# A change to a kernel

A Trainium2 kernel in raw Bass. Each change is traced through the code before it is run; then its result is given, and at the end why.

## The inputs

From the reference program:

~~~python
D_MODEL = 1024
BATCH = 1
SEQ = 256
DEPTH = 2
CHUNK = 64
Q_BLOCK = 128
HEAD_DIM = 64
EPS = 1e-6
NEG_INF = -1e30
A_HEADS = 8
A_KV_HEADS = 2
A_GROUP = A_HEADS // A_KV_HEADS
A_WINDOW = 128
A_WIN_CHUNKS = A_WINDOW // CHUNK
B_HEADS = 8
IDX_HEADS = 8
IDX_DIM = 32
TOPK_MAX = 256
C_HEADS = 8
C_Q_LORA = 384
C_KV_LORA = 256
C_NOPE = 64
C_ROPE = 32
C_V = 64
ROPE_BASE = 10000.0
NUM_BUCKETS = 32
MAX_DISTANCE = 128
N_BRANCH = 3
BRANCH_W = A_HEADS * HEAD_DIM
XA_HEADS = 4
XA_HEAD_DIM = D_MODEL // XA_HEADS
N_MEM = 256
D_FF = 3584
N_EXPERTS = 8
TOP_K_EXPERTS = 2
IN_SPLITS = (A_HEADS * HEAD_DIM, A_KV_HEADS * HEAD_DIM, A_KV_HEADS * HEAD_DIM,
             B_HEADS * HEAD_DIM, HEAD_DIM, HEAD_DIM,
             IDX_HEADS * IDX_DIM, IDX_DIM, IDX_HEADS,
             C_Q_LORA, C_KV_LORA, C_ROPE,
             N_BRANCH * D_MODEL)
IN_COLS = sum(IN_SPLITS)
kernel_name = "chunk_causal_hybrid_gated_mixers_moe"
~~~

## The kernel

This version passes the check below. Parts that the changes do not touch are left out, as marked.

~~~python
from contextlib import ExitStack, contextmanager
import numpy as np
import concourse.bass as bass
from concourse import mybir
F32 = mybir.dt.float32
F32R = mybir.dt.float32r
I32 = mybir.dt.int32
ALU = mybir.AluOpType
ACT = mybir.ActivationFunctionType
AX = mybir.AxisListType
P = 128
S = 256
NT = S // P
D = 1024
# ... lines 15 to 27 left out
E = 8
# ... lines 29 to 40 left out
C_IDENT, C_IOTA, C_TRI, C_ONES = 0, 128, 256, 384
C_COS, C_SIN, C_FLIP, N_CONST = 512, 544, 576, 704
# ... lines 43 to 66 left out
        self.total, self.steps, self.per_trip = {}, {}, {}
        self.total.update({(b, reader): 0 for b in range(8) for reader in ("act", "dve")})
        self.length, self.names = {}, {}
        self.loop, self.i, self.pair = None, None, None
# ... lines 71 to 73 left out
        self.total[s] = 0
        self.names[s] = name
        return s
    def mark(self, sem, *step, by=1):
        self.total[sem] += by
        self.last = (self.names[sem], self.total[sem], self.loop)
        if step:
            self.steps[step] = self.last
        return by
# ... lines 83 to 86 left out
        return (self.pair if self.names[sem] in self.by_pair else self.i) * per_trip + value if per_trip else value
    def at(self, *step):
        if self.known is None:
            return 1
        name, value, loop = self.known[0][step]
        if loop is None or loop != self.loop:
            return value
        return (self.pair if name in self.by_pair else self.i) * self.known[1][(loop, name)] + value
    @contextmanager
    def perhaps(self):
        after = dict(self.total)
        yield
        self.total = after
# ... lines 100 to 112 left out
        before = dict(self.total)
# ... lines 114 to 125 left out
        before = dict(self.total)
# ... lines 127 to 210 left out
def trunk(nc, a, out, consts, onehot, known):
    with ExitStack() as ctx:
        tally = Tally(nc, ctx, known)
        mark, same, now, at, previous, final = tally.mark, tally.same, tally.now, tally.at, tally.previous, tally.final
# ... lines 215 to 235 left out
        cst = place("cst", [P, N_CONST])
        lora_gain = place("lora_gain", [P, C_QL + C_KVL])
        stats = place("stats", [P, 96])
# ... lines 239 to 271 left out
        gate = place("gate", [P, NT, D], offset=region + 64 * K1 + 512)
# ... lines 273 to 276 left out
        y_junk = place("y_junk", [P, NT, D], offset=biasA_at + 8 * K1)
# ... lines 278 to 292 left out
        pick = place("pick", [P, NT, 2 * P], F32R, offset=region + 16 * K1)
        scatter = place("scatter", [P, NT, P], F32R, offset=region + 18 * K1)
        y_hi = place("y_hi", [P, D], F32R, offset=region + 19 * K1)
        h_hi = [place(f"h_hi{t}", [P, D], F32R, offset=region + (23, 60)[t] * K1) for t in range(NT)]
        h_lo = place("h_lo", [P, NT, D], F32R, offset=h_at)
        y_lo = place("y_lo", [P, D], F32R, offset=region + 56 * K1)
# ... lines 299 to 305 left out
        tab = place("tab", [P, 2, E + 2, 4], offset=region + 27 * K1)
        cur = place("cur", [P, 2, 4], offset=region + 27 * K1 + 512)
        gate_back = place("gate_back", [P, 2], offset=region + 27 * K1 + 576)
# ... lines 309 to 320 left out
        bank_full = [sem(f"bank{b}_full") for b in range(8)]
        act_freed = [sem(f"bank{b}_freed_by_act") for b in range(8)]
        dve_freed = [sem(f"bank{b}_freed_by_dve") for b in range(8)]
# ... lines 324 to 329 left out
        expert_step = sem("expert_step")
        gather_full = sem("gather_full")
        gather_high = sem("gather_high")
        gather_low = sem("gather_low")
# ... lines 334 to 336 left out
        high_ready = sem("high_ready")
# ... lines 338 to 348 left out
        norm_ready = sem("norm_ready")
# ... lines 350 to 361 left out
        squares_ready = sem("squares_ready")
        table_loaded = sem("table_loaded")
        top_ready = sem("top_ready")
        vector_step = sem("vector_step")
        y_high = sem("y_high")
        x_loaded = [sem(f"x{q}_loaded") for q in range(2)]
        ident_loaded = sem("ident_loaded")
# ... lines 369 to 373 left out
        bank = [ctx.enter_context(nc.psum_tensor(f"bank{b}", [P, 512], F32)) for b in range(8)]
        ident = cst[:, C_IDENT:C_IDENT + P]
        def heads(ap, n):
            return ap.rearrange("p (h k) -> p h k", h=n)
        def load_unit(sp, n, src, size, l_base=None, m=None):
            slot = n % RAW_SLOTS
            if n >= RAW_SLOTS:
                if m is None:
                    sp.wait_ge(low_ready, last_piece[n - RAW_SLOTS] + 1)
                else:
                    sp.wait_ge(low_ready, now(low_ready, l_base + 2 * (m - RAW_SLOTS) + 2))
            sp.dma_start(raw[:, slot, 0:size].rearrange("p (k n) -> p k n", k=src.shape[1]), src).then_inc(
# ... lines 386 to 393 left out
        class Splitter:
            def __init__(self, eng, high):
                self.eng, self.high, self.next = eng, high, 0
            def one(self, p, unit, off, size):
# ... lines 398 to 405 left out
                else:
                    self.eng.wait_ge(high_ready, now(high_ready, p + 1))
                    self.eng.tensor_tensor(wlo[:, ps, 0:size], src, whi[:, ps, 0:size].bitcast(F32),
                                           ALU.subtract).then_inc(low_ready, mark(low_ready, "low", p))
# ... lines 410 to 439 left out
        FIN_COLS = {"experts": 72, "experts2": 78}
# ... lines 441 to 490 left out
        def fill(pe, b, reader):
            if tally.total[b, "act"]:
                pe.wait_ge(act_freed[b], now(act_freed[b], tally.total[b, "act"]))
            if tally.total[b, "dve"]:
                pe.wait_ge(dve_freed[b], now(dve_freed[b], tally.total[b, "dve"]))
            tally.total[b, reader] += 1
        MIXERS = {
# ... lines 498 to 502 left out
        def half_sq(l, q, t):
            c = HALF_SQ + 4 * l + 2 * q + t
            return stats[:, c:c + 1]
        def dense_pe(pe, turn_rest, turn_next):
# ... lines 507 to 513 left out
            def piece(p, jobs, half=None, hidden=None):
# ... lines 515 to 533 left out
                pe.wait_ge(low_ready, at("low", p))
# ... lines 535 to 574 left out
            pe.wait_ge(expert_step, at("dense", "zero"))
# ... lines 576 to 583 left out
        def dense_act(act, sp_):
# ... lines 585 to 587 left out
            def silu(g, free):
                act.wait_ge(piece_used, at(g, "G"))
# ... lines 590 to 636 left out
        def dense_out(dve, c):
            dve.wait_ge(piece_used, at("dense", "out", c))
            cs = slice(512 * c, 512 * c + 512)
            for t in range(NT):
                b = 4 + 2 * t + c
                dve.tensor_tensor(x[:, t, cs], bank[b][:, :], x[:, t, cs], ALU.add).then_inc(
# ... lines 643 to 649 stand in the diff
                pe.wait_ge(high_copied, at("h_hi", t))
            for n_ in (0, 2):
                if which == "next":
                    for b in GATHER[n_:n_ + 2]:
                        j = 3 if b in (0, 2) else 2
                        if b < 2:
# ... lines 656 to 684 stand in the diff
            l, u0, p0, trips, rnd = MIXERS[g]
            for b in GATHER:
                if tally.total[b, "act"]:
# ... lines 688 to 702 stand in the diff
                    p = p0 + q[0]
                    q[0] += 1
                    pe.wait_ge(high_ready, at("high", p))
                    hi, lo = acts
# ... lines 707 to 710 left out
                    pe.wait_ge(low_ready, at("low", p))
# ... lines 712 to 717 left out
                def columns(name, j, first=0, last=None):
                    b0 = 0 if name == "G" else 2
                    width = BLOCKS[j][1]
                    if first == 0:
                        for c in range(width // 512):
# ... lines 723 to 728 stand in the diff
                            parts = [(per * i + c, b0, per * i + c == 0, per * i + c == KD - 1) for c in range(per)]
                        piece((xg_hi, xg_lo), parts, False)
                    same(g, name, j)
                def down(j, first=0, last=None):
                    parts = hid_parts(j)
                    n = 4 * len(parts)
                    if j == 0 and first == 0:
                        fill(pe, 4, "dve")
                        fill(pe, 5, "dve")
# ... lines 738 to 743 left out
                def turn_hidden(j):
                    for c, (b, col, k) in enumerate(hid_parts(j)):
                        pe.wait_ge(dve_freed[2 + c], at(g, "act", j, c))
                        fill(pe, b, "dve")
                        for i in range(4):
                            ins = pe.transpose(bank[b][:, i * P:(i + 1) * P], hidw[:, j % 2, col + i * P:col + (i + 1) * P], ident)
                        ins.then_inc(bank_full[b], mark(bank_full[b], g, "hid", j, c))
                N = len(BLOCKS)
                for j in range(N):
                    columns("G", j)
# ... lines 754 to 756 left out
                    else:
                        back_pe(pe, g, "previous", 0)
                        fill(pe, 5, "act")
                        for t in range(NT):
                            ins = pe.transpose(bank[5][:, t * P:(t + 1) * P], pick[:, t, 0:P].bitcast(F32), ident)
                        ins.then_inc(bank_full[5], mark(bank_full[5], g, "scatter"))
                        columns("U", j, last=4)
                        back_pe(pe, g, "previous", 1)
                        columns("U", j, first=4)
                    if j == N - 1:
                        down(j - 1, last=2)
                        turn_hidden(j)
                        with pe.If(second > 0):
                            gather_pe(pe, g, "next")
                        down(j - 1, first=2)
                    elif j:
# ... lines 773 to 786 stand in the diff
                for n_, b in enumerate(GATHER):
                    act.wait_ge(gather_full, at(g, "gather", which, n_))
                    act.activation(xg_hi[:, 2 * n_:2 * n_ + 2], heads(bank[b][:, :], 2),
                                   ACT.Copy).then_inc(gather_high, mark(gather_high, "hi", g, "gather", which, n_))
# ... lines 791 to 794 left out
            def take_y(which, full):
                for nb in range(2):
                    act.wait_ge(full[nb][0], full[nb][1])
                    act.activation(y_hi[:, 512 * nb:512 * nb + 512], bank[4 + nb][:, :], ACT.Copy).then_inc(
                        y_high, mark(y_high, g, "y high", nb, which))
# ... lines 800 to 802 left out
            with tally.pairs(act, g, trips) as (expert, second):
# ... lines 804 to 813 left out
                def silu(j):
                    act.wait_ge(piece_used, at(g, "G", j))
# ... lines 816 to 823 left out
                act.wait_ge(bank_full[BACK[1][1]], at(g, "back", "previous", 1, 1))
                act.wait_ge(bank_full[5], at(g, "scatter"))
                act.activation(scatter[:, :, :], heads(bank[5][:, 0:2 * P], 2),
# ... lines 827 to 839 left out
                with act.If(second > 0):
                    high_gathered("next")
                with act.If(second < 1):
                    move_second()
                pieces(7)
            take_y("last", [(bank_full[4], final(g, "out0")), (piece_used, final(g, "out1"))])
# ... lines 846 to 860 stand in the diff
                    dve.wait_ge(gather_high, at("hi", g, "gather", which, n_))
                    dve.tensor_tensor(xg_lo[:, 2 * n_:2 * n_ + 2], heads(bank[b][:, :], 2), xg_hi[:, 2 * n_:2 * n_ + 2].bitcast(F32),
                                      ALU.subtract).then_inc(gather_low, mark(gather_low, g, "gathered", which, n_))
            def take_y(which):
                for nb in range(2):
                    dve.wait_ge(y_high, at(g, "y high", nb, which))
                    cs = slice(512 * nb, 512 * nb + 512)
                    dve.tensor_tensor(y_lo[:, cs], bank[4 + nb][:, :], y_hi[:, cs].bitcast(F32), ALU.subtract).then_inc(
# ... lines 869 to 885 stand in the diff
                def pieces(n):
                    for _ in range(n):
                        sp_.one(p0 + q[0], u0 + q[0] // 2, PIECE * (q[0] % 2), PIECE)
                        q[0] += 1
# ... lines 890 to 894 left out
                def act_times_up(j):
                    dve.wait_ge(piece_used, at(g, "U", j))
                    for c in range(BLOCKS[j][1] // 512):
                        cs = slice(512 * c, 512 * c + 512)
                        dve.wait_ge(act_freed[c], at(g, "silu", j, c))
                        dve.tensor_tensor(hidw[:, j % 2, cs], hidw[:, j % 2, cs], bank[2 + c][:, :], ALU.mult).then_inc(
# ... lines 901 to 910 left out
                dve.wait_ge(bank_full[5], at(g, "scatter"))
                find_row("next", tab[:, rnd, bass.ds(e + 1, 2), :])
                for t in range(NT):
                    for side in range(2):
                        pieces(1)
                        find_places("next", t, side)
# ... lines 917 to 933 left out
                with dve.If(second > 0):
                    low_gathered("next")
                with dve.If(second < 1):
                    dve.tensor_copy(xg_lo[:, :, 0:P], xg_lo[:, :, P:2 * P].bitcast(F32)).then_inc(
                        xg_moved_low, mark(xg_moved_low, g, "moved", 1))
                pieces(7)
# ... lines 940 to 945 stand in the diff
            for t in range(NT):
                dve.scalar_tensor_tensor(rt[:, 0, t], bank[7][:, t * E:(t + 1) * E], rstd(1, "ffn", t), r_bias[:, :],
                                         ALU.mult, ALU.add).then_inc(*((dve_freed[7], mark(dve_freed[7], "logits")) if t else
                                                                       (vector_step, mark(vector_step))))
            dve.wait_ge(dve_freed[7], at("logits"))
            def step(ins):
                ins.then_inc(vector_step, mark(vector_step))
                dve.wait_ge(vector_step, tally.total[vector_step])
            for t in range(NT):
                dve.max(rt[:, 8, t], rt[:, 0, t]).then_inc(vector_step, mark(vector_step))
            dve.wait_ge(vector_step, tally.total[vector_step])
# ... lines 957 to 959 left out
            for t in range(NT):
                dve.match_replace(rt[:, 1, t], rt[:, 8, t], rt[:, 0, t], TAKEN).then_inc(vector_step, mark(vector_step))
            dve.wait_ge(vector_step, tally.total[vector_step])
            dve.tensor_scalar(rt[:, 5], rt[:, 1], 0.5 * TAKEN, None, ALU.is_lt).then_inc(choice_ready, mark(choice_ready, "chosen"))
            dve.wait_ge(choice_ready, at("chosen"))
            step(dve.tensor_scalar(rt[:, 9], rt[:, 5], -4096.0, 4096.0, ALU.mult, ALU.add))
            dve.wait_ge(exp_ready, at("rexp", 1))
            step(dve.tensor_tensor(rt[:, 7], rt[:, 6], rt[:, 5], ALU.mult))
            step(dve.tensor_reduce(rs[:, 6:8], rt[:, 7], AX.X, ALU.add))
            step(dve.reciprocal(rs[:, 8:10], rs[:, 6:8]))
            gates_of = rs[:, 8:10].unsqueeze(2).to_broadcast([P, NT, E])
            for rnd in range(2):
# ... lines 972 to 977 stand in the diff
        def split_h(dve, t):
            dve.wait_ge(high_copied, at("h_hi", t))
            dve.scalar_tensor_tensor(h_lo[:, t, :], h[:, t, :], rstd(1, "ffn", t), h_hi[t][:, :].bitcast(F32), ALU.mult,
                                     ALU.subtract).then_inc(norm_ready, mark(norm_ready, "h_lo", t))
        def route_again(dve):
            dve.tensor_reduce(rs[:, 10:11], bank[6][:, 16:24], AX.X, ALU.max).then_inc(dve_freed[6], mark(dve_freed[6], "ranks"))
            dve.wait_ge(dve_freed[6], at("ranks"))
            dve.tensor_scalar(more[:, :], rs[:, 10:11], P + 0.5, None, ALU.is_gt).then_inc(more_known, mark(more_known, "more"))
            dve.tensor_scalar(tab[:, 1, 0:E, 0:2], tab[:, 0, 0:E, 0:2], -float(P), None, ALU.add).then_inc(vector_step, mark(vector_step))
            dve.wait_ge(vector_step, tally.total[vector_step])
# ... lines 988 to 999 stand in the diff
                while units[n] is not None:
                    src, k0, ku, col, width = units[n]
                    view = src.rearrange("(k p) n -> p k n", p=P)[:, k0:k0 + ku, col:col + width]
                    load_unit(sp, n, view, ku * width)
                    n += 1
                    if n == 1:
                        sp.wait_ge(x_loaded[0], at("x_in", 0))
                        sp.dma_start(cst[:, C_IDENT + P:], consts[:, C_IDENT + P:]).then_inc(
                            consts_loaded, mark(consts_loaded, "consts", by=16))
            def dense_gu(j, n, base=None, m0=0, halves=(0, 1, 0, 1), sides=(0, 0, 1, 1)):
                view = a["ffn_w_gu"].rearrange("e (k p) n -> p (e k) n", p=P)
                for m in range(4):
                    src = view[:, 4 * halves[m]:4 * halves[m] + 4, bass.ds(512 * j + F * sides[m], 512)]
                    load_unit(sp, n + m, src, RAW, base, None if base is None else m0 + m)
            def dense_down(k, n, base=None, m0=0):
                view = a["ffn_w_down"].rearrange("e (k p) n -> p (e k) n", p=P)
                for m in range(2):
                    load_unit(sp, n + m, view[:, bass.ds(k + 2 * m, 2), :], RAW, base, None if base is None else m0 + m)
            def expert_trip(g, expert):
                l, u0, p0, trips, rnd = MIXERS[g]
                stream = mixer_stream(a["moe_w_gu"][0], a["moe_w_down"][0])
                for m, (_, src, row, ku, col, width) in enumerate(stream):
                    view = src[bass.ds(expert, 1)].rearrange("e (k p) n -> p (e k) n", p=P)[:, row // P:row // P + ku, col:col + width]
                    load_unit(sp, u0 + m, view, ku * width, p0, m)
            straight(0)
            dense_gu(0, U0, halves=(0, 0, 1, 1), sides=(0, 1, 0, 1))
            with tally.trips(sp, "dense", J - 1) as i:
# ... lines 1027 to 1035 left out
            def store_out(g):
                for t in range(NT):
                    sp.wait_ge(y_normed, at(g, "fin", "y", t))
                    sp.dma_start(out.rearrange("b (t p) d -> p (b t) d", p=P)[:, t:t + 1, :], y_out[:, t:t + 1, :]).then_inc(
                        out_stored, mark(out_stored, g, "out_stored", t, by=16))
            sp.wait_ge(more_known, at("more"))
            again = sp.value_load(more[0:1, 0:1], min_val=0, max_val=1)
            store_out("experts")
            with tally.perhaps(), sp.If(again > 0):
                sp.wait_ge(out_stored, at("experts", "out_stored", 1))
# ... lines 1046 to 1048 left out
                sp.wait_ge(out_stored, at("experts2", "out_stored", 1))
            sp.wait_ge(out_stored, at("experts", "out_stored", 1))
            sp.drain()
        @block.gpsimd
        def _(pool):
            pool.memset(one_row[:, :], 1.0).then_inc(pool_step, mark(pool_step, "ones"))
            pool.wait_ge(pool_step, at("ones"))
            pool.memset(stats[:, 95:96], -0.5).then_inc(pool_step, mark(pool_step, "half"))
# ... lines 1057 to 1062 left out
            def power(key, cols):
                pool.wait_ge(mean_ready, at(*key, "ms"))
                c0, n = cols
                pool.tensor_tensor(stats[:, c0 + 2 * n:c0 + 3 * n], stats[:, c0 + n:c0 + 2 * n],
                                              stats[:, 95:96].to_broadcast([P, n]), ALU.pow).then_inc(
# ... lines 1068 to 1070 left out
            pool.dma_start(bias_rows[:, :, :], bass.AP(tensor=bias_dram.ap().tensor, offset=0, ap=[[1, P], [384, 16], [1, S]])
                           ).then_inc(bias_loaded, mark(bias_loaded, "bias_rows", by=16))
# ... lines 1073 to 1087 left out
            def rope(l):
                pool.wait_ge(consts_loaded, at("consts"))
                cos = cst[:, C_COS:C_COS + 32].rearrange("p (t r) -> p t r", t=NT)
                sin = cst[:, C_SIN:C_SIN + 32].rearrange("p (t r) -> p t r", t=NT)
                def turn(x1, x2, c, s_, tmp, key):
# ... lines 1093 to 1097 left out
                    pool.tensor_tensor(x2, tmp[2], tmp[3], ALU.add).then_inc(rope_step, mark(rope_step, l, key, "done"))
# ... lines 1099 to 1116 left out
            for l in range(DEPTH):
                if l:
                    pool.wait_ge(norm_ready, at(l - 1, "ffn", "h", 1, 1))
                    load_gain(0, (l, "mix", "gain"), a["norm_mix"][l])
                if l:
                    pool.wait_ge(norm_ready, at(l - 1, "lora", "h", 1))
# ... lines 1123 to 1139 left out
                pool.wait_ge(norm_ready, at(l, "xa", "h", 1))
# ... lines 1141 to 1150 left out
            pool.wait_ge(norm_ready, at(1, "ffn", "h", 1, 1))
            load_gain(0, ("fin", "gain"), a["final_norm"])
            def final_power(g):
                c = FIN_COLS[g]
                for t in range(NT):
                    pool.wait_ge(mean_ready, at(g, "fin", "ms", t))
                    pool.tensor_tensor(stats[:, c + 4 + t:c + 5 + t], stats[:, c + 2 + t:c + 3 + t], stats[:, 95:96],
                                       ALU.pow).then_inc(rstd_ready, mark(rstd_ready, g, "fin", "rstd", t))
# ... lines 1159 to 1165 left out
        def _(act):
            sp_ = Splitter(act, True)
            def square(key, src, dst, col):
                act.activation(dst, src, ACT.Square, accum_out=stats[:, col:col + 1]).then_inc(
                    squares_ready, mark(squares_ready, *key))
            def half_square(l, q, t):
                cs = slice(512 * q, 512 * q + 512)
                act.activation(merged[:, t, cs], x[:, t, cs], ACT.Square, accum_out=half_sq(l, q, t)).then_inc(
                    squares_ready, mark(squares_ready, l, "ffn", "half", q, t))
            def norm_sums(l, name, src, junk):
                c0, n = cols(l, name)
                if tally.total[squares_ready]:
                    act.wait_ge(squares_ready, tally.total[squares_ready])
# ... lines 1179 to 1196 left out
            def softmax(l, m, t, n_heads, nk, buf, extra=None, name=None, b0=0):
                st = sstats[:, MIX[m], t]
                act.wait_ge(max_ready, at(l, m, "nmax", t))
                for hh in range(n_heads):
                    act.activation(buf[:, hh, 0:nk], buf[:, hh, 0:nk], ACT.Exp, bias=st[:, 0, hh:hh + 1],
                                              accum_out=st[:, 1, hh:hh + 1]).then_inc(
# ... lines 1203 to 1207 left out
            def normalise(l, m, t, buf):
                st = sstats[:, MIX[m], t]
                act.wait_ge(inverse_ready, at(l, m, "inverse", t))
                for hh in range(4, 8):
                    act.activation(buf[:, hh, 0:NK[t]], buf[:, hh, 0:NK[t]], ACT.Copy, scale=st[:, 3, hh:hh + 1]).then_inc(
                        probs_by_act, mark(probs_by_act, l, m, "P by act", t))
# ... lines 1214 to 1228 left out
            def gates(l, name, b):
                act.wait_ge(half_ready, at(l, "half", 1))
                for t in range(NT):
                    evac(l, name, b, t, lambda bb: [(gate[:, t, 512 * b:512 * b + 512], bb[:, 0:512], 1.0)], ACT.Tanh)
# ... lines 1233 to 1235 left out
                    act.activation(dst[:, 2 * j:2 * j + 2, :], heads(bank[4 + j][:, :], 2),
                                   ACT.Copy).then_inc(act_freed[4 + j], mark(act_freed[4 + j], "bias" + m, j))
            def relu(l, t):
                for r in range(4):
# ... lines 1240 to 1245 stand in the diff
                act.wait_ge(bank_full[6 + q], at("gain spread", q))
                act.activation(gain[0][:, 512 * q:512 * q + 512], bank[6 + q][:, :], ACT.Copy).then_inc(
                    act_freed[6 + q], mark(act_freed[6 + q], 0, "mix", "gain", q))
            act.wait_ge(bank_full[4], at("bias_vec"))
# ... lines 1250 to 1252 left out
            act.dma_start(bias_dram.ap(), bias_vec[:, :]).then_inc(bias_stored, mark(bias_stored, "bias_stored", by=16))
            for l in range(DEPTH):
# ... lines 1255 to 1259 left out
                if l == 0:
                    act.wait_ge(x_loaded[1], at("x_in", 1))
                else:
                    for t in range(NT):
                        for c in range(2):
                            act.wait_ge(dve_freed[4 + 2 * t + c], at("dense", "added", t, c))
                norm_sums(l, "mix", x, merged if l else gate)
# ... lines 1267 to 1300 left out
                act.wait_ge(squares_ready, at(l, "mix", "ssq", 1))
# ... lines 1302 to 1405 left out
                if tally.total[squares_ready]:
                    act.wait_ge(squares_ready, tally.total[squares_ready])
# ... lines 1408 to 1422 left out
                if l:
# ... lines 1424 to 1436 left out
                    act.activation(stats[:, 94:95], stats[:, 95:96], ACT.Silu).then_inc(exp_ready, mark(exp_ready, "silu's table"))
                    mixer_act(act, sp_, "experts")
                else:
                    dense_act(act, sp_)
# ... lines 1441 to 1449 stand in the diff
            with tally.perhaps(), act.If(again > 0):
                mixer_act(act, sp_, "experts2")
                final_squares("experts2")
            act.drain()
        @block.tensor
        def _(pe):
            def linear(l, name, b, hi, lo, *turned, first=0, last=None):
# ... lines 1457 to 1459 left out
                if first == 0:
                    for t in range(NT):
                        fill(pe, lin_bank(l, name, b, t),
                             "act" if name[0] == "G" else "dve" if name in BOTH_DVE else ("act", "dve")[t])
                for n_, (u, off, k0, kp) in list(enumerate(blk.pieces))[first:last]:
                    p = blk.piece0 + n_
# ... lines 1466 to 1478 left out
                    pe.wait_ge(low_ready, at("low", p))
# ... lines 1480 to 1491 left out
            def linear_turned(l, name, b, hi, lo, *turned, first=0, last=None):
# ... lines 1493 to 1508 left out
                for n_, (u_, off, k0, kp) in list(enumerate(blk.pieces))[first:last]:
# ... lines 1510 to 1519 left out
                    pe.wait_ge(low_ready, at("low", p))
# ... lines 1521 to 1546 left out
            def turn_probs(l, m, t, buf):
                for i, (b, _, _) in enumerate(prob_jobs(m, NK[t])):
                    kt, g = i // 2, i % 2
                    if i == 0:
                        pe.wait_ge(probs_by_dve, at(l, m, "P by dve", t))
                    if i == 1:
                        pe.wait_ge(probs_by_act, at(l, m, "P by act", t))
# ... lines 1554 to 1591 left out
            pe.wait_ge(ident_loaded, at("ident"))
            for l in range(DEPTH):
# ... lines 1594 to 1610 left out
                if l == 0:
                    pe.wait_ge(consts_loaded, at("consts"))
# ... lines 1613 to 1651 left out
                for t in range(NT):
                    pe.wait_ge(norm_ready, at(l, "lora", "h", t))
# ... lines 1654 to 1824 left out
        def _(dve):
# ... lines 1826 to 1850 left out
            def times_gain(l, name, q, t):
                cs = slice(512 * q, 512 * q + 512)
# ... lines 1853 to 1936 left out
            def masked_line(l, t):
                dve.memset(smC[t][0:64, :, NK[t] - 64:NK[t]], NEG).then_inc(vector_step, mark(vector_step))
                dve.wait_ge(vector_step, tally.total[vector_step])
# ... lines 1940 to 1945 left out
            def merge(l, name, b, t, first):
                bk = lin_bank(l, name, b, t)
                dve.wait_ge(summed(l, name, b, t), at("lin", l, name, b, t))
                dve.wait_ge(act_freed[lin_bank(l, "G" + name[1], b, t)], at("evac", l, "G" + name[1], b, t))
                cs = slice(512 * b, 512 * b + 512)
                if first:
                    dve.scalar_tensor_tensor(merged[:, t, cs], gate[:, t, cs], 1.0, bank[bk][:, 0:512], ALU.add, ALU.mult).then_inc(
                        dve_freed[bk], mark(dve_freed[bk], "merge", l, name, b, t))
                else:
                    dve.scalar_tensor_tensor(gate[:, t, cs], gate[:, t, cs], 1.0, bank[bk][:, 0:512], ALU.add, ALU.mult).then_inc(
                        dve_freed[bk], mark(dve_freed[bk], "gated", l, name, b, t))
                    dve.wait_ge(dve_freed[bk], at("gated", l, name, b, t))
                    dve.tensor_tensor(merged[:, t, cs], merged[:, t, cs], gate[:, t, cs], ALU.add).then_inc(
                        merged_ready, mark(merged_ready, "merge", l, name, b, t))
            def add_to_x(l, name, b, t):
                bk = lin_bank(l, name, b, t)
                dve.wait_ge(summed(l, name, b, t), at("lin", l, name, b, t))
                cs = slice(512 * b, 512 * b + 512)
# ... lines 1964 to 1968 left out
            def index_scores(l, t):
                nk = NK[t]
                sc = score[:, t, 0:nk]
                for n_, hh in enumerate([r + 4 * g for r in range(4) for g in range(2)]):
# ... lines 1973 to 1984 left out
                    else:
                        ins.then_inc(vector_step, mark(vector_step))
                        dve.wait_ge(vector_step, tally.total[vector_step])
                dve.memset(score[0:64, t, nk - 64:nk], NEG).then_inc(vector_step, mark(vector_step))
                dve.wait_ge(vector_step, tally.total[vector_step])
            def topk(l, t, first, last):
                sc = score[:, t, 0:NK[t]]
                for r in range(first, last):
                    dve.max(top8[:, :], sc).then_inc(vector_step, mark(vector_step))
                    dve.wait_ge(vector_step, tally.total[vector_step])
                    dve.match_replace(sc, top8[:, :], sc, TAKEN).then_inc(vector_step, mark(vector_step))
                    dve.wait_ge(vector_step, tally.total[vector_step])
# ... lines 1997 to 1999 left out
            for l in range(DEPTH):
                if l == 0:
                    for q in range(2):
                        dve.wait_ge(act_freed[6 + q], at(0, "mix", "gain", q))
                        dve.wait_ge(x_loaded[q], at("x_in", q))
# ... lines 2005 to 2027 left out
                if l == 0:
                    dve.wait_ge(sinks_loaded, at("sinks"))
                    dve.tensor_scalar(sinks[:, :, 1, :], sinks[:, :, 0, :], -1.0, None, ALU.mult).then_inc(vector_step, mark(vector_step))
                    dve.wait_ge(vector_step, tally.total[vector_step])
# ... lines 2032 to 2225 left out
                if not l:
                    sp_.dense(P0, 2)
                    dve.memset(hidT_hi[:, 0, 0].bitcast(F32), 0.0).then_inc(expert_step, mark(expert_step, "dense", "zero"))
# ... lines 2229 to 2234 left out
                for q in range(2):
                    for t in range(NT):
                        dve.wait_ge(squares_ready, at(l, "ffn", "half", q, t))
                c = HALF_SQ + 4 * l
                dve.tensor_tensor(stats[:, c0:c0 + 2], stats[:, c:c + 2], stats[:, c + 2:c + 4], ALU.add).then_inc(
                    vector_step, mark(vector_step))
                dve.wait_ge(vector_step, tally.total[vector_step])
                dve.tensor_scalar(stats[:, c0 + 2:c0 + 4], stats[:, c0:c0 + 2], 1.0 / D, EPS, ALU.mult, ALU.add).then_inc(
# ... lines 2243 to 2249 left out
                if l:
                    route(dve)
                    mixer_dve(dve, sp_, "experts", lambda: (split_h(dve, 1), route_again(dve)))
# ... lines 2253 to 2255 left out
                    dve.wait_ge(gain_loaded[0], at(1, "mix", "gain"))
                    for t in range(NT):
                        times_gain(1, "mix", 0, t)
                sp_.next = segments[l][1] + PIECES * segments[l][2]
# ... lines 2260 to 2266 stand in the diff
                for t in range(NT):
                    dve.wait_ge(rstd_ready, at(g, "fin", "rstd", t))
                    dve.scalar_tensor_tensor(y_out[:, t, :], x[:, t, :], stats[:, c + 4 + t:c + 5 + t], gain[0][:, :],
                                             ALU.mult, ALU.mult).then_inc(y_normed, mark(y_normed, g, "fin", "y", t))
            dve.wait_ge(more_known, at("more"))
            again = dve.value_load(more[0:1, 0:1], min_val=0, max_val=1)
            final_norm("experts")
            with tally.perhaps(), dve.If(again > 0):
                mixer_dve(dve, sp_, "experts2")
                final_norm("experts2")
# ... lines 2277 to 2281 left out
def build(fresh, shapes):
    known = None
    for _ in range(2):
        nc = fresh()
        a = {n: nc.dram_tensor(f"in_{n}", shapes[n], F32, kind="ExternalInput").ap() for n in _INS}
        consts = nc.dram_tensor("in_consts", [P, N_CONST], F32, kind="ExternalInput").ap()
        onehot = nc.dram_tensor("in_onehot", [BUCKETS, 384], F32, kind="ExternalInput").ap()
        out = nc.dram_tensor("out", [1, S, D], F32, kind="ExternalOutput").ap()
        tally = trunk(nc, a, out, consts, onehot, known)
# ... lines 2291 to 2300 left out
~~~

## The check

Each version is built for the chip and then run in the instruction-level simulator with its race detector on. The run must end, and the outputs must be finite and agree with the reference within bounds. A version can fail by a data race, a semaphore race, a deadlock, NaN or inf, wrong values, a read of memory that it has not written, or a refusal by the build. The simulator fills memory that was never written with NaN and refuses most reads of bytes that still belong to an earlier tile.

## Change 1, to the kernel above

~~~diff
--- before.py
+++ after.py
@@ -643,7 +643,7 @@
                     dve_freed[b], mark(dve_freed[b], "dense", "added", t, c))
             for t in range(NT):
                 dve.wait_ge(dve_freed[4 + 2 * t + c], at("dense", "added", t, c))
-        GATHER = (1, 3, 0, 2)
+        GATHER = (0, 1, 2, 3)
         def gather_pe(pe, g, which):
             pe.wait_ge(expert_step, at(g, "pick", which))
             for t in range(NT):
@@ -656,29 +656,32 @@
                             pe.wait_ge(act_freed[b], at(g, "silu", j, b))
                         else:
                             pe.wait_ge(dve_freed[b], at(g, "act", j, b - 2))
-                for low in range(2):
-                    for t in range(NT):
-                        if low:
-                            pe.wait_ge(norm_ready, at("h_lo", t))
-                        for q in range(2):
-                            b = GATHER[n_ + q]
+                for q in range(2):
+                    b = GATHER[n_ + q]
+                    for low in range(2):
+                        for t in range(NT):
+                            if low:
+                                pe.wait_ge(norm_ready, at("h_lo", t))
                             for i in range(2):
                                 k = 2 * (n_ + q) + i
                                 src = h_lo[:, t] if low else h_hi[t]
                                 ins = pe.matmul(bank[b][:, i * 2 * P:(i + 1) * 2 * P], src[:, k * P:(k + 1) * P], pick[:, t, :],
                                                 start=not low and t == 0 and i == 0, stop=bool(low) and t == NT - 1 and i == 1)
-                            if low and t == NT - 1:
-                                ins.then_inc(gather_full, mark(gather_full, g, "gather", which, n_ + q))
+                    ins.then_inc(gather_full, mark(gather_full, g, "gather", which, n_ + q))
         def back_pe(pe, g, which, t):
             pe.wait_ge(dve_freed[4], at(g, "y", 0, which))
             pe.wait_ge(dve_freed[5], at(g, "y", 1, which))
             for nb in range(2):
-                b = BACK[t][nb]
-                fill(pe, b, "dve")
-                pe.matmul(bank[b][:, :], scatter[:, t], y_hi[:, 512 * nb:512 * nb + 512], start=True, stop=False)
-                pe.matmul(bank[b][:, :], scatter[:, t], y_lo[:, 512 * nb:512 * nb + 512], start=False,
-                          stop=True).then_inc(bank_full[b], mark(bank_full[b], g, "back", which, t, nb))
+                back_product(pe, g, which, t, nb)
+        def back_product(pe, g, which, t, nb):
+            b = back_bank(which, t, nb)
+            fill(pe, b, "dve")
+            pe.matmul(bank[b][:, :], scatter[:, t], y_hi[:, 512 * nb:512 * nb + 512], start=True, stop=False)
+            pe.matmul(bank[b][:, :], scatter[:, t], y_lo[:, 512 * nb:512 * nb + 512], start=False,
+                      stop=True).then_inc(bank_full[b], mark(bank_full[b], g, "back", which, t, nb))
         BACK = ((6, 7), (6, 7))
+        def back_bank(which, t, nb):
+            return 2 + nb if which == "last" and t else BACK[t][nb]
         def hid_parts(j):
             return [(6 + c, 512 * c, 8 * (j == len(BLOCKS) - 1) + 4 * c) for c in range(BLOCKS[j][1] // 512)]
         def mixer_pe(pe, g):
@@ -688,15 +691,13 @@
                     pe.wait_ge(act_freed[b], now(act_freed[b], tally.total[b, "act"]))
                 if tally.total[b, "dve"]:
                     pe.wait_ge(dve_freed[b], now(dve_freed[b], tally.total[b, "dve"]))
-            gather_pe(pe, g, "first")
             fill(pe, 4, "dve")
             fill(pe, 5, "dve")
             pe.wait_ge(expert_step, at(g, "nothing"))
             for nb in range(2):
                 pe.matmul(bank[4 + nb][:, :], scatter[:, 0], hT_hi[:, 0:2, :], start=True,
                           stop=True).then_inc(bank_full[4 + nb], mark(bank_full[4 + nb], g, "empty", nb))
-            for n_ in range(4):
-                pe.wait_ge(gather_low, at(g, "gathered", "first", n_))
+            gather_pe(pe, g, "first")
             with tally.pairs(pe, g, trips) as (expert, second):
                 q = [0]
                 def piece(acts, parts, ends):
@@ -723,6 +724,8 @@
                             fill(pe, b0 + c, "act" if name == "G" else "dve")
                     per = PIECE // width
                     for i in list(range(KD // per))[first:last]:
+                        if name == "G" and j == 0 and i % 2 == 0:
+                            pe.wait_ge(gather_low, tally.pair * 4 + at(g, "gathered", "first", max(i // 2, 1)))
                         if per == 1:
                             parts = [(i, b0 + c, i == 0, i == KD - 1) for c in range(2)]
                         else:
@@ -773,14 +776,14 @@
                         down(j - 1)
                 down(N - 1)
                 same(g, "out1")
-                with pe.If(second > 0):
-                    pe.wait_ge(gather_low, at(g, "gathered", "next", 3))
                 with pe.If(second < 1):
                     pe.wait_ge(xg_moved, at(g, "moved", 0))
                     pe.wait_ge(xg_moved_low, at(g, "moved", 1))
                 pe.wait_ge(act_freed[5], at(g, "scatter_out"))
             for t in range(NT):
-                back_pe(pe, g, "last", t)
+                for nb in range(2):
+                    pe.wait_ge(dve_freed[4 + nb], at(g, "y", nb, "last"))
+                    back_product(pe, g, "last", t, nb)
         def mixer_act(act, sp_, g):
             l, u0, p0, trips, rnd = MIXERS[g]
             def high_gathered(which):
@@ -846,15 +849,15 @@
         def mixer_dve(dve, sp_, g, meanwhile=lambda: None):
             l, u0, p0, trips, rnd = MIXERS[g]
             def find_row(which, row):
-                if which == "first":
-                    dve.memset(gate_back[:, :], 0.0).then_inc(expert_step, mark(expert_step, g, "gate back", which))
-                else:
+                if which == "next":
                     dve.tensor_copy(gate_back[:, :], cur[:, 0, 2:4]).then_inc(expert_step, mark(expert_step, g, "gate back", which))
-                dve.wait_ge(expert_step, at(g, "gate back", which))
+                    dve.wait_ge(expert_step, at(g, "gate back", which))
                 dve.tensor_copy(cur[:, :, :], row).then_inc(expert_step, mark(expert_step, g, "cur", which))
             def find_places(which, t, q):
-                dve.wait_ge(expert_step, at(g, "cur", which))
-                dve.tensor_scalar(pick[:, t, q * P:(q + 1) * P], cst[:, C_IOTA:C_IOTA + P], cur[:, q, t:t + 1], None,
+                if which == "next":
+                    dve.wait_ge(expert_step, at(g, "cur", which))
+                place_of = cur[:, q, t:t + 1] if which == "next" else tab[:, rnd, q, t:t + 1]
+                dve.tensor_scalar(pick[:, t, q * P:(q + 1) * P], cst[:, C_IOTA:C_IOTA + P], place_of, None,
                                   ALU.is_equal).then_inc(expert_step, mark(expert_step, g, "pick", which))
             def low_gathered(which):
                 for n_, b in enumerate(GATHER):
@@ -869,17 +872,18 @@
                         dve_freed[4 + nb], mark(dve_freed[4 + nb], g, "y", nb, which))
             def add_back(which, t):
                 for nb in range(2):
-                    b = BACK[t][nb]
+                    b = back_bank(which, t, nb)
                     dve.wait_ge(bank_full[b], at(g, "back", which, t, nb))
                     cs = slice(512 * nb, 512 * nb + 512)
                     dve.scalar_tensor_tensor(x[:, t, cs], bank[b][:, :], gate_back[:, t:t + 1], x[:, t, cs], ALU.mult,
                                              ALU.add).then_inc(dve_freed[b], mark(dve_freed[b], g, "added", which, t, nb))
-            find_row("first", tab[:, rnd, 0:2, :])
+            if g == "experts2":
+                nothing_yet(dve, g)
             for t in range(NT):
                 for q in range(2):
                     find_places("first", t, q)
-            dve.memset(scatter[:, :, :].bitcast(F32), 0.0).then_inc(expert_step, mark(expert_step, g, "nothing"))
             meanwhile()
+            find_row("first", tab[:, rnd, 0:2, :])
             low_gathered("first")
             with tally.pairs(dve, g, trips) as (e, second):
                 q = [0]
@@ -940,6 +944,9 @@
             take_y("last")
             for t in range(NT):
                 add_back("last", t)
+        def nothing_yet(dve, g):
+            dve.memset(gate_back[:, :], 0.0).then_inc(expert_step, mark(expert_step, g, "gate back", "first"))
+            dve.memset(scatter[:, :, :].bitcast(F32), 0.0).then_inc(expert_step, mark(expert_step, g, "nothing"))
         def route(dve):
             dve.wait_ge(bank_full[7], at("logits_turned"))
             dve.wait_ge(router_loaded, at("r_b"))
@@ -972,6 +979,7 @@
                 dve.tensor_tensor(tab[:, rnd, 0:E, 2:4].rearrange("p e t -> p t e"), rt[:, 7], gates_of, ALU.mult).then_inc(
                     vector_step, mark(vector_step))
             dve.memset(tab[:, :, E:, :], 4096.0).then_inc(vector_step, mark(vector_step))
+            nothing_yet(dve, "experts")
             dve.wait_ge(bank_full[6], at("places"))
             step(dve.tensor_tensor(tab[:, 0, 0:E, 0:2].rearrange("p e t -> p t e"), bank[6][:, 0:16].rearrange("p (t e) -> p t e", t=NT),
                                    rt[:, 9], ALU.add))
@@ -988,12 +996,8 @@
         block = ctx.enter_context(nc.Block())
         @block.sync
         def _(sp):
-            x_in = a["x"].rearrange("b (t p) d -> p (b t) d", p=P)
             sp.dma_start(gain_row[:, :], a["norm_mix"][0:1, :]).then_inc(
                 first_gain_loaded, mark(first_gain_loaded, 0, "mix", "gain row", by=16))
-            sp.dma_start(ident, consts[:, C_IDENT:C_IDENT + P]).then_inc(ident_loaded, mark(ident_loaded, "ident", by=16))
-            sp.dma_start(x[:, :, 0:512], x_in[:, :, 0:512]).then_inc(x_loaded[0], mark(x_loaded[0], "x_in", 0, by=16))
-            sp.dma_start(x[:, :, 512:1024], x_in[:, :, 512:1024]).then_inc(x_loaded[1], mark(x_loaded[1], "x_in", 1, by=16))
             n = 0
             def straight(l):
                 nonlocal n
@@ -1240,6 +1244,10 @@
                     act.wait_ge(bank_full[4 + r], at(l, "IB", t, r))
                     v = bank[4 + r][:, 0:2 * NK[t]]
                     act.activation(v, v, ACT.Relu, scale=(I_D * I_H) ** -0.5).then_inc(relu_ready, mark(relu_ready, l, "relu", t, r))
+            x_in = a["x"].rearrange("b (t p) d -> p (b t) d", p=P)
+            act.dma_start(x[:, :, 0:512], x_in[:, :, 0:512]).then_inc(x_loaded[0], mark(x_loaded[0], "x_in", 0, by=16))
+            act.dma_start(ident, consts[:, C_IDENT:C_IDENT + P]).then_inc(ident_loaded, mark(ident_loaded, "ident", by=16))
+            act.dma_start(x[:, :, 512:1024], x_in[:, :, 512:1024]).then_inc(x_loaded[1], mark(x_loaded[1], "x_in", 1, by=16))
             act.dma_start(onehot_sb[:, :], onehot).then_inc(table_loaded, mark(table_loaded, "onehot", by=16))
             act.dma_start(table_sb[:, :], a["rel_bias"]).then_inc(table_loaded, mark(table_loaded, "table", by=16))
             for q in range(2):
@@ -1441,9 +1449,12 @@
                 sp_.next = segments[l][1] + PIECES * segments[l][2]
             def final_squares(g):
                 for t in range(NT):
-                    act.wait_ge(dve_freed[BACK[t][0]], at(g, "added", "last", t, 0))
-                    act.wait_ge(dve_freed[BACK[t][1]], at(g, "added", "last", t, 1))
-                    square((g, "fin", "ssq", t), x[:, t, :], y_junk[:, t, :], FIN_COLS[g] + t)
+                    for nb in range(2):
+                        b = back_bank("last", t, nb)
+                        act.wait_ge(dve_freed[b], at(g, "added", "last", t, nb))
+                        cs = slice(512 * nb, 512 * nb + 512)
+                        act.activation(y_junk[:, t, cs], x[:, t, cs], ACT.Square, accum_out=half_sq(0, nb, t)).then_inc(
+                            squares_ready, mark(squares_ready, g, "fin", "ssq", nb, t))
             act.wait_ge(more_known, at("more"))
             again = act.value_load(more[0:1, 0:1], min_val=0, max_val=1)
             final_squares("experts")
@@ -2260,7 +2271,10 @@
             def final_norm(g):
                 c = FIN_COLS[g]
                 for t in range(NT):
-                    dve.wait_ge(squares_ready, at(g, "fin", "ssq", t))
+                    dve.wait_ge(squares_ready, at(g, "fin", "ssq", 1, t))
+                    dve.tensor_tensor(stats[:, c + t:c + t + 1], half_sq(0, 0, t), half_sq(0, 1, t), ALU.add).then_inc(
+                        vector_step, mark(vector_step))
+                    dve.wait_ge(vector_step, tally.total[vector_step])
                     dve.tensor_scalar(stats[:, c + 2 + t:c + 3 + t], stats[:, c + t:c + t + 1], 1.0 / D, EPS, ALU.mult,
                                       ALU.add).then_inc(mean_ready, mark(mean_ready, g, "fin", "ms", t))
                 dve.wait_ge(gain_loaded[0], at("fin", "gain"))
~~~

### Trace

1. The diff in order.
   - `GATHER` becomes (0, 1, 2, 3): which bank holds which two chunks of the gathered rows.
   - `gather_pe`: bank-major loops, one `gather_full` increment per bank.
   - `back_pe` split into `back_product`; `back_bank` sends "last", t = 1 to banks 2 and 3.
   - `mixer_pe`: "empty" product into banks 4 and 5 moves before the first gather; four `gather_low` waits go.
   - `columns`: new `gather_low` waits in G of j = 0.
   - Trip end: `gather_low` "next" wait goes; the "last" products wait per half.
   - `mixer_dve`: `find_row`, `find_places`, `add_back` altered; `cur` copied after `meanwhile()`; the zeroing of `gate_back` and `scatter` moves to `nothing_yet`, called in `route` or at the start of "experts2".
   - x and `ident` loads move from the sync queue to the Activation queue.
   - `final_squares` and `final_norm` work in halves through `half_sq(0, ...)`.

2. Gather accumulation. For bank b the order is now low 0: t 0 (i 0, 1), t 1 (i 0, 1); then low 1 likewise. `start` holds only at low 0, t 0, i 0. By the Trainium skill's PSUM page that clears the whole 2 KiB bank's bits, so i = 1 overwrites its own columns and later products add. `ins` after the loops is low 1, t 1, i 1, so `gather_full` rises on the bank's last product. Chunk k = 2(n_+q)+i matches `xg_hi[:, 2 * n_:2 * n_ + 2]` filled from `GATHER[n_]`. Closed.

3. Gather "next" into banks still in use? With (0, 1) first, the waits are silu j = 3 for bank 0 and silu j = 2 for bank 1; then act j = 3 for bank 2 and j = 2 for bank 3. The last block is 512 wide, so banks 1 and 3 were last used at j = 2. `turn_hidden(3)` has already waited for `dve_freed[2]` of j = 3. No new cycle: neither ScalarE nor VectorE needs a gathered bank before producing those increments.

4. New `gather_low` waits. U at j = 0 is cut at `last=4` and `first=4`, which fits eight pieces of width 1024. Even i = 0, 2, 4, 6 give max(i//2, 1) = 1, 1, 2, 3. Before piece 0 both banks 0 and 1 have been evacuated by both readers, since VectorE waits `gather_high` before each `gather_low`. Pieces 2n and 2n+1 read chunks from n_ = n, covered each time. Banks 2 and 3 are first written by U, after the wait for index 3.

5. Do the values hold over trips? With the count at base, "first" gives base+1 to base+4. Trip 0: pair 0, base+2 is the first wait. Trip 1: pair 0, already met. Its "next" gather brings base+8. Trip 2 needs pair 1: 4 + base + 2 = base+6, two "next" increments. Is pair 1 on trip 2? `xg_moved` is waited only when `second < 1`, so it too needs pair 0, 1, 2 on even trips, and `gather_low` "next" needed pair 0 on trip 1. Both fit i // 2. The lines setting `pair` are left out; `at` uses `self.pair` in the same arithmetic. Odd trips read the moved half, still waited by `xg_moved` and `xg_moved_low`.

6. Removed trip-end wait, after trip 7: banks 0 to 3 hold a gather that nobody uses but two engines read. Can "last", t = 1 write bank 2 under those reads? `fill(pe, 2, "dve")` does not count gathers. The products first wait `dve_freed[4 + nb]` of y "last", which VectorE issues after `low_gathered("next")`. The PSUM page gives VectorE a strict FIFO queue; the passing `route` also waits only `dve_freed[7]` of its t = 1 operation before reading the t = 0 result. Each low read itself followed ScalarE's high read. The same chain protects banks 0 and 1 for "experts2".

7. Last products by half. (t 0, nb 0) waits y 0, which stands on `y_hi` and `y_lo` columns 0 to 511; nb 1 waits y 1. Banks run 6, 7, 2, 3, and `add_back` and `final_squares` both use `back_bank`. `fill` counts banks 2 and 3 as "dve", and `add_back` increments `dve_freed[b]` once each. Closed.

8. Moved zeroing. `expert_step` order in "experts": gate back, nothing, four picks, cur. The PE waits "nothing" before the empty product and "pick" before the gather; both are counts on one engine's semaphore. `gate_back` is first read by `add_back("previous")` after `bank_full`, which descends from the PE's wait on "nothing", so its memset is complete. In "experts2" the earlier last products that read `scatter` were awaited through `bank_full`.

9. Does memsetting `scatter` (region + 18 KiB, 1 KiB) and `gate_back` inside `route` hit live bytes? `pick` ends at 18 KiB, `y_hi` starts at 19 KiB, `tab` occupies 320 bytes from 27 KiB, `cur` is at +512 and 32 bytes long, `gate_back` at +576. No overlap there. `rt[:, 9]` is read after it; the placement of `rt` is left out. `route` begins after the turned logits, so mixer buffers under this region have been consumed. Nothing printed shows an overlap.

10. `cur` and pick. `place_of` reads `tab[:, rnd, q, t:t+1]`, the same numbers that `cur` would copy. In round 0 the last `tab` write is a waited `step`; in round 1 `route_again` waited. The copy into `cur` is no longer awaited directly, yet the first reader is `find_row("next")`. In between, `gather_low` increments issued after the copy are waited by the PE, whose results VectorE awaits before the "scatter" point. Ordered by that chain.

11. Empty product first. It reads `hT_hi` and zeroed `scatter` before the gather. `hT_hi` served the router already, so it is written; finite times zero is zero. ScalarE takes the first gather, then y, in the PE's new order's compatible sense: neither blocks the other.

12. Load move. `x_loaded`, `ident_loaded` are each incremented by 16 once, now from the Activation queue; VectorE waits by name for both `x_loaded`, and the PE for `ident_loaded`. The sync engine's wait on `x_loaded[0]` needs only ScalarE's first instruction. Legal by the DMA page: ScalarE issues hardware DMAs.

13. Final squares. `half_sq(0, nb, t)` are layer 0 columns, read long before. ScalarE squares one half after that half's `dve_freed`; `final_norm` waits the nb = 1 count, which includes nb = 0, adds, waits `vector_step`, then scales. Sum over 1024 columns is preserved. In "experts2" the columns are rewritten only after further VectorE results, which follow the earlier sums.

14. Weighing. No certain fault was met. The riskiest new access is the "last" product into banks 2 and 3 after the final unused gather, closed by `pe.wait_ge(dve_freed[4 + nb], at(g, "y", nb, "last"))` behind VectorE's queue order. What remains is unseen placement around the early `scatter` memset. The forecast is that the version passes.

Verdict before the run: it passes the check (chance of passing: 80 in 100).

### Result

The version passed the check. It also gave the right result on a Trainium2 chip.

## Why change 1 passed

A near version failed with a data race:

~~~text
PsumBankConflict: PSUM bank conflict (core 0): PE WRITE(bank0) and the earlier DVE READ(bank0) both use PSUM bank 0, partitions 0-31, and nothing orders them: the earlier instruction is DVE instruction #824 and engine PE is only synchronized with DVE instructions through #822.
Prior Instruction I-13338 : DVE TensorTensor wait:S[gather_high]>=3 out=[dt.float32r@xg_lo_117_set+1024:[[2048, 128], [1, 512]]] in=[dt.float32@bank0_set:[[512, 128], [1, 512]], dt.float32@xg_hi_116_set+1024:[[2048, 128], [1, 512]]] op=AluOpType.subtract  update:S[gather_low]++1
[cut]
~~~

From that version to this one:

~~~diff
--- before.py
+++ after.py
@@ -644,5 +644,5 @@
             for t in range(NT):
                 dve.wait_ge(dve_freed[4 + 2 * t + c], at("dense", "added", t, c))
-        GATHER = (1, 3, 0, 2)
+        GATHER = (0, 1, 2, 3)
         def gather_pe(pe, g, which):
             pe.wait_ge(expert_step, at(g, "pick", which))
@@ -726,5 +726,5 @@
                     for i in list(range(KD // per))[first:last]:
                         if name == "G" and j == 0 and i % 2 == 0:
-                            pe.wait_ge(gather_low, tally.pair * 4 + at(g, "gathered", "first", i // 2))
+                            pe.wait_ge(gather_low, tally.pair * 4 + at(g, "gathered", "first", max(i // 2, 1)))
                         if per == 1:
                             parts = [(i, b0 + c, i == 0, i == KD - 1) for c in range(2)]
~~~

The weakest place is the start of G at j = 0. The four `gather_low` waits before the trips are gone, yet G's products write banks 0 and 1, where the gather's rows still have to be read by ScalarE and then VectorE.

The near version had `GATHER = (1, 3, 0, 2)` and waited for index `i // 2`, so piece 0 waited only for index 0, which is bank 1. Bank 0 was index 2. The message agrees: the unordered read is of bank 0, waits `gather_high` >= 3, writes `xg_lo` at +1024 = 4 chunks of 256, and is #824, while the PE is synchronized through #822; #822 is likely the index 0 read.

Here indices 0 and 1 are banks 0 and 1, and `max(i // 2, 1)` makes piece 0 wait for both. Banks 2 and 3 are first written by U, after the wait for index 3 at i = 6. Changing the order alone would leave bank 1 open at piece 0 (not run).

The rule: an engine's write to a PSUM bank must be ordered after another engine's earlier read of it in the same 32-partition quadrant. The message reports its breach, and the Trainium skill's PSUM page says the hardware does not arbitrate such a collision.

The trace in hindsight. Step 4 decided it: the wait values 1, 1, 2, 3 put both reads of banks 0 and 1 before piece 0, which is exactly what the near version lacked. Step 5's recount of base+6 on trip 2 agrees with two "next" increments. Step 14 ranks the "last" product into banks 2 and 3 as the riskiest access, though step 4 holds the place that broke nearby. The pass settles, for the simulator, the doubts left open: the placement of `rt` and the early `scatter` memset (step 9), the unprinted lines that set `pair` (step 5), and `hT_hi` being written before the empty product (step 11). The 1024 width in step 4 was inferred, since `BLOCKS` is left out.

To carry over. When one blanket wait before a loop is split into a wait per piece, list for each piece both the data it reads and the PSUM banks it writes, and check that the awaited index covers the other engine's last read of every one of those banks.
